# A change to a kernel

A Trainium2 kernel in Tile for eight cores. Each change is traced through the code before it is run; then its result is given, and at the end why.

## The inputs

From the reference program:

~~~python
D_MODEL = 1024
BATCH = 1
SEQ = 1024
DEPTH = 1
CHUNK = 64
D_MIX = D_MODEL
A_HEADS = 8
A_HEAD_DIM = 64
A_WIDTH = A_HEADS * A_HEAD_DIM
IDX_HEADS = 8
IDX_DIM = 32
TOPK_MAX = 256
B_HEADS = 4
B_KEY_DIM = 64
B_VAL_DIM = 128
B_WIDTH = B_HEADS * B_VAL_DIM
B_KEY_WIDTH = B_HEADS * B_KEY_DIM
GATE_RANK = 16
GATE_NORMALIZER = 16.0
N_BUCKETS = 32
MAX_DISTANCE = 128
D_FF = ((8 * D_MODEL + 3 * 256 - 1) // (3 * 256)) * 256
EPS = 1e-6
NEG = -1e30
SPLIT_SIZES = (
    A_WIDTH, A_WIDTH, A_WIDTH,
    IDX_HEADS * IDX_DIM, IDX_DIM, IDX_HEADS,
    B_KEY_WIDTH, B_KEY_WIDTH, B_WIDTH,
    GATE_RANK, B_WIDTH,
)
D_IN = sum(SPLIT_SIZES)
kernel_name = "hymba_dsa_gla_streaming_block"
_drawn_inputs = setup_float32
def setup_float32(seed: int = 0) -> dict:
    key = jax.random.key(0)
    ks = jax.random.split(key, 16)
    f32 = jnp.float32
    nrm = lambda k, shape, s: jax.random.normal(k, shape, f32) * s
    return {
        "x": nrm(ks[0], (BATCH, SEQ, D_MODEL), 1.0),
        "norm_mix": 1.0 + nrm(ks[1], (DEPTH, D_MODEL), 0.02),
        "w_in": nrm(ks[2], (DEPTH, D_MODEL, D_IN), D_MODEL ** -0.5),
        "w_gate_up": nrm(ks[3], (DEPTH, GATE_RANK, B_KEY_WIDTH), GATE_RANK ** -0.5),
        "b_gate": nrm(ks[4], (DEPTH, B_KEY_WIDTH), 0.01),
        "gla_norm": 1.0 + nrm(ks[5], (DEPTH, B_WIDTH), 0.02),
        "w_out": nrm(ks[6], (DEPTH, D_MIX, D_MODEL), D_MIX ** -0.5),
        "rel_bias": nrm(ks[7], (N_BUCKETS, A_HEADS), 0.2),
        "norm_ffn": 1.0 + nrm(ks[8], (DEPTH, D_MODEL), 0.02),
        "w_ffn_gate": nrm(ks[9], (DEPTH, D_MODEL, D_FF), D_MODEL ** -0.5),
        "w_ffn_up": nrm(ks[10], (DEPTH, D_MODEL, D_FF), D_MODEL ** -0.5),
        "w_ffn_down": nrm(ks[11], (DEPTH, D_FF, D_MODEL), D_FF ** -0.5),
        "norm_final": 1.0 + nrm(ks[12], (D_MODEL,), 0.02),
    }
def setup_float32(seed=0):
    import zlib
    import numpy as np
    out = dict(_drawn_inputs(seed))
    spreads = {}
    factors = {'b_gate': 8.0, 'gla_norm': 6.463, 'rel_bias': 4.689, 'norm_ffn': 4.352, 'norm_final': 2.89}
    for name, (base, spread) in spreads.items():
        noise = np.random.default_rng([zlib.crc32(name.encode()), seed]).standard_normal(out[name].shape)
        drawn = base * np.exp(spread * noise) if base else spread * noise
        out[name] = __import__('jax').numpy.asarray(drawn.astype(out[name].dtype))
    for name, factor in factors.items():
        out[name] = (out[name] * factor).astype(out[name].dtype)
    return out
def setup_inputs():
    return {k: jnp.asarray(v).astype(jnp.bfloat16) for k, v in setup_float32(0).items()}
~~~

## The kernel

This version passes the check below. Parts that the changes do not touch are left out, as marked.

~~~python
import math
from contextlib import ExitStack
import ml_dtypes
import numpy as np
import concourse.bass as bass
import concourse.tile as tile
from concourse import mybir
from concourse.libnrt import PhysicalAddress, get_dma_mask_from_physical, logical_to_physical_core_id
F32 = mybir.dt.float32
BF = mybir.dt.bfloat16
AF = mybir.ActivationFunctionType
ALU = mybir.AluOpType
AX = mybir.AxisListType
PSUM = bass.MemoryType.PSUM
NEG = -1e30
GROUP = [list(range(8))]
EPS = 1e-6
C_QA, C_KA, C_VA, C_QI, C_KI, C_WI, C_QB, C_KB, C_VB, C_GD, C_OG, C_END = (
    0, 512, 1024, 1536, 1792, 1824, 1832, 2088, 2344, 2856, 2872, 3384)
def input_shard_spec():
    return {"x": (None, ("core_a", "core_b", "hbm"), None)}
def _bucket(rel):
    n = np.abs(rel)
    nf = np.maximum(n, 1).astype(np.float32)
    large = 8 + (np.log(nf / np.float32(8)) / np.float32(math.log(16)) * np.float32(8)).astype(np.int32)
    return np.where(rel > 0, 16, 0) + np.where(n < 8, n, np.minimum(large, 15))
NR = 7
def _tables():
    rel = np.arange(384) - 255
    b = _bucket(rel)
    oh = np.zeros((32, 384), np.float32)
    oh[b, np.arange(384)] += 1.0
    oh[15, :] -= 1.0
    ident = np.concatenate([np.eye(128), np.eye(128)[::-1]], axis=1).astype(np.float32)
    fl = np.zeros((8, 128, 88), np.float32)
    w = 3.0 ** -np.arange(1, NR + 2)
    step = np.stack([w, -2.0 * w], 1)
    steps = np.concatenate([step, np.stack([w, -w], 1)[:NR], step[1:] - step[:-1]]).reshape(-1)
    for r in range(8):
        fl[r, :, 68:76] = np.where(np.arange(8) < 7 - r, NEG, 0.0)
        fl[r, :, :r] = 1.0
        for half in range(2):
            rows = slice(64 * half, 64 * half + 64)
            n = 128 * r + 64 * half + 64
            up = math.sqrt((n - 256) / 256) if n > 256 else 0.0
            dn = math.sqrt(255 / (n - 255)) if n > 256 else 0.0
            fl[r, rows, 8] = 1.0 / n
            fl[r, rows, 9] = 1.00001 / n
            width, dn = (up + dn) * 1.0002, dn * 1.0001
            fl[r, rows, 13], fl[r, rows, 14] = -dn + width / 3, dn - 2 * width / 3
            fl[r, rows, 24:24 + 2 * (3 * NR + 1)] = width * steps
            fl[r, rows, 12] = 3e38 if n > 256 else -1e29
        fl[r, :, 16], fl[r, :, 17] = 1.0, -1.0
        fl[r, :, 80:88] = np.arange(8)
    j = np.arange(1024)
    tie = np.stack([-(j // 256) * 256.0, -(j % 256) * 1.0]).astype(np.float32) * np.float32(2.0 ** -60)
    bf = lambda a: a.astype(ml_dtypes.bfloat16)
    return bf(oh), bf(ident), fl, bf(tie)
def kernel(tc, ins, outs):
    nc = tc.nc
    oh_np, id_np, fl_np, tie_np = _tables()
    oh_d = nc.inline_tensor(oh_np, name="oh_const")
    id_d = nc.inline_tensor(id_np, name="id_const")
    fl_d = nc.inline_tensor(fl_np, name="fl_const")
    tie_d = nc.inline_tensor(tie_np, name="tie_const")
    w_in = ins["w_in"]
    V, S, G, T, SP = nc.vector, nc.scalar, nc.gpsimd, nc.tensor, nc.sync
    with ExitStack() as es:
        pool = es.enter_context(tc.tile_pool(name="p", bufs=1))
        wk2 = es.enter_context(tc.tile_pool(name="wk2", bufs=2))
        big = es.enter_context(tc.tile_pool(name="big", bufs=1))
        psa = es.enter_context(tc.tile_pool(name="psa", bufs=2, space=PSUM))
        psb = es.enter_context(tc.tile_pool(name="psb", bufs=4, space=PSUM))
        dram = es.enter_context(tc.tile_pool(name="dr", bufs=1, space=bass.MemoryType.DRAM))
        E_ = mybir.EngineType
        es.enter_context(tc.manual_schedule(engines={E_.PE, E_.Activation, E_.DVE, E_.Pool, E_.SP}))
        def sb(shape, dt, name):
            return pool.tile(shape, dt, name=name)
        def pa(name="pa"):
            return psa.tile([128, 1024], F32, name=name, tag="pa")
        def pb(name="pb"):
            return psb.tile([128, 512], F32, name=name, tag="pb")
        def pt(name="pt"):
            return psb.tile([128, 512], F32, name=name, tag="pb")[:].bitcast(BF).rearrange("p (k r) -> p k r", k=8)
        done = []
        def after(later, earlier):
            tc.add_manual_dep(later.ins, earlier.ins.name, mybir.DependencyInfo(mybir.DependencyClass.Sync, mybir.DependencyReason.DATA), reason="load order")
# ... lines 88 to 93 left out
        def rt(reg, shape, dt, name, at=None):
            n = 1
            for d in shape[1:]:
                n *= d
            nbytes = (n * (4 if dt == F32 else 2) + 31) // 32 * 32
            if at is not None:
                return big.tile(shape, dt, name=name, offset=at)
            t_ = big.tile(shape, dt, name=name, offset=cur[reg])
            cur[reg] += nbytes
            assert cur[reg] <= lim[reg], (reg, name, cur[reg] - lim[reg])
            return t_
        def load(out, in_, lag=4):
            d_ = SP.dma_start(out=out, in_=in_)
            if len(done) >= lag:
                after(d_, done[-lag])
            done.append(d_)
            return d_
        def small(out, in_):
            return SP.dma_start(out=out, in_=in_)
        woff = [A0]
        def win(c0, c1, name):
            n = c1 - c0
            t_ = big.tile([128, 8, n], BF, name=name, offset=woff[0])
            woff[0] += (8 * n * 2 + 31) // 32 * 32
            return t_, w_in[0, :, c0:c1].rearrange("(k p) c -> p k c", p=128)
        wz = sb([128, 512], BF, "wz")
        V.memset(wz[:].bitcast(F32), 0.0)
        def keep_hot(n, dst, dep=None):
            for i in range(n):
                m_ = T.matmul(dst, lhsT=wz[:, 0:128], rhs=wz[:], start=True, stop=True)
                if dep is not None and i == 0:
                    after(m_, dep)
        hot0 = pb("hot0")
        pid_t = T.partition_id()
        keep_hot(3, hot0[:])
        warm = sb([1, 2], F32, "warm")
        V.memset(warm[:, 0:1], 1.0)
        S.activation(out=warm[:, 1:2], in_=warm[:, 0:1], func=AF.Softplus)
        ident = sb([128, 128], BF, "ident")
        small(ident[:], id_d[:, 0:128])
        xt = sb([128, 1024], BF, "xt")
        small(xt[:], ins["x"][0, :, :])
        g8 = sb([8, 128], BF, "g8")
        small(g8[:], ins["norm_mix"][0, :].rearrange("(k p) -> k p", k=8))
        w_idx, src = win(C_QI, C_QB, "w_idx")
        small(w_idx[:], src)
        gx = sb([8, 128], BF, "gx")
        small(gx[0:8, :], ins["norm_ffn"][0, :].rearrange("(k p) -> k p", k=8))
        w_gd, src = win(C_GD, C_OG, "w_gd")
        small(w_gd[:], src)
        wgu = sb([16, 256], BF, "wgu")
        small(wgu[:], ins["w_gate_up"][0, :, :])
        bgt = sb([1, 256], BF, "bgt")
        small(bgt[:], ins["b_gate"][0:1, :])
        oht = rt("B", [32, 384], BF, "oht")
        small(oht[:], oh_d[:, :])
        rbt = sb([32, 8], BF, "rbt")
        small(rbt[:], ins["rel_bias"][:, :])
        flip_ = sb([128, 128], BF, "flip_")
        small(flip_[:], id_d[:, 128:256])
        tiet = sb([2, 1024], BF, "tiet")
        small(tiet[:], tie_d[:, :])
        vmt = sb([128, 1024], BF, "vmt")
        cft = sb([128, 385], F32, "cft")
        w_b, src_b = win(C_QB, C_VB, "w_b")
        load(w_b[:, 0:4, :], src_b[:, 0:4, :])
        flt = sb([128, 88], F32, "flt")
        SP.dma_start(out=flt[:], in_=fl_d[bass.ds(SP.partition_id(), 1), :, :].rearrange("o p c -> (o p) c"))
        c16 = sb([128, 128], F32, "c16")
        def tables():
            G.tensor_copy(out=vmt[:].rearrange("p (j c) -> p j c", j=8), in_=flt[:, 68:76].unsqueeze(2).to_broadcast([128, 8, 128]))
            G.memset(vmt[0:64, 960:1024], NEG)
            G.memset(c16[:], -1.0 / 16)
            G.memset(cft[:, 384:385], -1.0 / 16)
            G.affine_select(out=cft[:, 0:128], in_=c16[:], pattern=[[1, 128]], base=0, channel_multiplier=-1, compare_op=ALU.is_ge, fill=0.0)
            G.affine_select(out=cft[:, 256:384], in_=c16[:], pattern=[[-1, 128]], base=-1, channel_multiplier=1, compare_op=ALU.is_ge, fill=0.0)
            G.tensor_copy(out=cft[:, 128:256], in_=cft[:, 0:128])
            G.tensor_scalar(out=cft[0:64, 128:256], in0=cft[0:64, 0:128], scalar1=1.0 / 16, scalar2=None, op0=ALU.add)
        kbuf = rt("C", [128, 15, 4, 128], BF, "kbuf")
        VB0 = cur["C"]
        vbuf = rt("C", [128, 15, 512], BF, "vbuf")
        kib = rt("C", [128, 15, 128], BF, "kib")
        nb = rt("D", [128, 8, 256], BF, "nb")
# ... lines 177 to 183 left out
        V.memset(onesf[:], 1.0)
        ones2 = sb([2, 128], BF, "ones2")
        V.memset(ones2[:], 1.0)
        pid_v = V.partition_id()
        V.memset(kib[:, 0:7, :].bitcast(F32), 0.0)
        V.memset(qz[:].bitcast(F32), 0.0)
        G.memset(kbuf[:, 0:7, :, :].bitcast(F32), 0.0)
        G.memset(vbuf[:, 0:7, :].bitcast(F32), 0.0)
        def rstd_of(ss, n, name, eng=V, mul=1.0):
            r_ = sb(list(ss.shape), F32, name + "_r")
            eng.tensor_scalar(out=r_[:], in0=ss, scalar1=n * EPS, scalar2=mul, op0=ALU.add, op1=ALU.mult)
            G.tensor_tensor(out=r_[:], in0=r_[:], in1=epsn[:, 0:1].to_broadcast(list(ss.shape)), op=ALU.pow)
            return r_
        p1 = [pt(), pt()]
        pgT = pa()[:].bitcast(BF)
        T.transpose(pgT[:, 0:8], g8[:], ident[0:8, 0:8])
        for k in range(8):
            T.transpose(p1[k // 4][:, k % 4, :], xt[:, k * 128:(k + 1) * 128], ident[:])
        sq = rt("B", [128, 1024], BF, "sq")
        ss0 = sb([128, 1], F32, "ss0")
        S.activation(out=sq[:], in_=xt[:], func=AF.Square, accum_out=ss0[:])
        gT = sb([128, 8], F32, "gT")
        V.tensor_copy(out=gT[:], in_=pgT[:, 0:8])
        xT = rt("B", [128, 8, 128], BF, "xT")
        def scale_g(q):
            V.tensor_tensor(out=xT[:, 4 * q:4 * q + 4, :], in0=p1[q][:, 0:4, :], in1=gT[:, 4 * q:4 * q + 4].unsqueeze(2).to_broadcast([128, 4, 128]), op=ALU.mult)
        scale_g(0)
        r0 = rstd_of(ss0[:], 1024, "r0")
        scale_g(1)
        dg = sb([128, 128], F32, "dg")
        V.tensor_scalar(out=dg[:], in0=ident[:], scalar1=r0[:, 0:1], scalar2=32.0, op0=ALU.mult, op1=ALU.mult)
        V.tensor_scalar(out=r0[:], in0=r0[:], scalar1=32.0, scalar2=None, op0=ALU.mult)
        hot0 = pb("hot0")
        keep_hot(2, hot0[:])
        pk = pb()
        for k in range(8):
            for c in range(4):
                T.matmul(pk[32 * c:32 * c + 32, 0:128], lhsT=w_idx[:, k, 256:288], rhs=xT[:, k, :], start=(k == 0), stop=(k == 7), tile_position=(0, 32 * c))
        prb = pb()
        T.matmul(prb[:, 0:128], lhsT=onesf[:], rhs=dg[:], start=True, stop=True)
        rb = sb([128, 128], F32, "rb")
        S.copy(out=rb[:], in_=prb[:, 0:128])
        kis = rt("B", [128, 128], BF, "kis")
        V.tensor_tensor(out=kis[:], in0=pk[:, 0:128], in1=rb[:], op=ALU.mult)
        dmy = sb([128, 4], F32, "dmy")
        S.copy(out=dmy[:, 0:1], in_=kis[:, 0:1])
        S.copy(out=dmy[:, 1:2], in_=dmy[:, 0:1])
        gate2 = S.copy(out=dmy[:, 2:3], in_=dmy[:, 1:2])
        after(load(w_b[:, 4:8, :], src_b[:, 4:8, :]), gate2)
        w_vb, src = win(C_VB, C_GD, "w_vb")
        for kk in (0, 4):
            load(w_vb[:, kk:kk + 4, :], src[:, kk:kk + 4, :])
        with tc.collective(replica_groups=GROUP, shared_outs=[kib[:, 7:15, :]], sems=1) as cc:
            (rs,) = cc.sems
            cc.remote_dma_broadcast_einops(kib[:, 7:15, :], kis[:], remote_sem=rs, repeat="R p f -> S p R f")
            hT = rt("B", [128, 8, 128], BF, "hT")
            G.tensor_tensor(out=hT[:], in0=xT[:], in1=rb[:].unsqueeze(1).to_broadcast([128, 8, 128]), op=ALU.mult)
            pq = pa()
            for t in range(2):
                for k in range(8):
                    T.matmul(pq[:, t * 128:(t + 1) * 128], lhsT=w_idx[:, k, t * 128:(t + 1) * 128], rhs=xT[:, k, :], start=(k == 0), stop=(k == 7))
            for k in range(8):
                T.matmul(pq[:, 256:264], lhsT=xT[:, k, :], rhs=w_idx[:, k, 288:296], start=(k == 0), stop=(k == 7))
            T.transpose(pgT[:, 8:16], gx[:], ident[0:8, 0:8])
            gxT = sb([128, 8], F32, "gxT")
            S.copy(out=gxT[:], in_=pgT[:, 8:16])
            tables()
            pgd = pb()
            for k in range(8):
                T.matmul(pgd[0:16, 0:128], lhsT=w_gd[:, k, :], rhs=xT[:, k, :], start=(k == 0), stop=(k == 7))
            pn = pb()
            T.matmul(pn[0:8, 0:384], lhsT=rbt[:], rhs=oht[:], start=True, stop=True)
            nbs = sb([8, 384], BF, "nbs")
            S.copy(out=nbs[:], in_=pn[0:8, 0:384])
# ... lines 258 to 262 left out
            V.tensor_tensor(out=gd[:], in0=pgd[0:16, 0:128], in1=rb[0:16, :], op=ALU.mult)
            pz = pb()
            T.matmul(pz[:, 0:256], lhsT=gd[:], rhs=wgu[:], start=True, stop=False)
            T.matmul(pz[:, 0:256], lhsT=ones2[0:1, :], rhs=bgt[:], start=False, stop=True)
            sp = rt("B", [128, 256], F32, "sp")
            V.tensor_copy(out=qT2[:, :, 64:128], in_=qT[:, :, 64:128])
            wi = sb([128, 2, 2, 4], F32, "wi")
            V.tensor_scalar(out=wi[:], in0=pq[:, 256:264].rearrange("p (t j) -> p t j", t=2).unsqueeze(1).to_broadcast([128, 2, 2, 4]),
                            scalar1=r0[:, 0:1], scalar2=r0[:, 0:1], op0=ALU.mult, op1=ALU.mult)
            dw = rt("B", [128, 8, 128], BF, "dw")
            for h in range(4, 8):
                S.activation(out=dw[:, h, :], in_=ident[:], func=AF.Copy, scale=wi[:, 0, h // 4, h % 4:h % 4 + 1])
            S.activation(out=sp[:], in_=pz[:, 0:256], func=AF.Softplus, scale=-1.0)
            nbd = dram.tile([8, 384], BF, name="nbd")
            SP.dma_start(out=nbd[:], in_=nbs[:])
            w_k, src = win(C_KA, C_VA, "w_k")
            for kk in (0, 4):
                load(w_k[:, kk:kk + 4, :], src[:, kk:kk + 4, :])
            nbv = nbd[:]
            skew = bass.AP(nbv.tensor, nbv.offset, [[1, 128], [384, 8], [1, 256]])
            SP.dma_start(out=nb[:], in_=skew)
            w_v, src = win(C_VA, C_QI, "w_v")
            for kk in (0, 4):
                load(w_v[:, kk:kk + 4, :], src[:, kk:kk + 4, :])
            w_q, src = win(C_QA, C_KA, "w_q")
            for kk in (0, 4):
                load(w_q[:, kk:kk + 4, :], src[:, kk:kk + 4, :])
            w_og, src = win(C_OG, C_END, "w_og")
            for kk in (0, 4):
                load(w_og[:, kk:kk + 4, :], src[:, kk:kk + 4, :])
            cc.wait_inc(rs, 16, acquire=[kib[:, 7:15, :]])
        kwin = rt("B", [128, 8, 128], BF, "kwin")
        V.tensor_copy(out=kwin[:], in_=kib[:, bass.ds(pid_v, 8), :])
        for h in range(4):
            V.tensor_scalar(out=dw[:, h, :], in0=ident[:], scalar1=wi[:, 0, h // 4, h % 4:h % 4 + 1], scalar2=None, op0=ALU.mult)
        hot0 = pb("hot0")
        keep_hot(3, hot0[:])
        x_ = [pb("x_"), pb("x_")]
        units = [(c, t, j) for c in range(2) for t in range(2) for j in range(4)]
        rls = [None] * 16
        rsum = sb([128, 16], F32, "rsum")
        rsw = sb([128, 16], F32, "rsw")
        def qk_pair(u):
            if u % 6 == 4:
                dst = [pb("pd")[:], pb("pd")[:]]
                if u == 4:
                    keep_hot(2, dst[0])
            else:
                d2 = pa("pd")
                dst = [d2[:, 0:512], d2[:, 512:1024]]
            for i in range(2):
                c, t, j = units[u + i]
                js = slice(32 * j, 32 * j + 32)
                kw = kwin[js, c * 4:c * 4 + 4, :].rearrange("p s k -> p (s k)")
                d_ = dst[i]
                if c == 0:
                    T.matmul(d_, lhsT=qT[js, t, :], rhs=kw, start=True, stop=True, tile_position=(32 * j, 0))
                else:
                    T.matmul(d_[:, 0:448], lhsT=qT[js, t, :], rhs=kw[:, 0:448], start=True, stop=True, tile_position=(32 * j, 0))
                    T.matmul(d_[:, 448:512], lhsT=qT2[js, t, :], rhs=kw[:, 448:512], start=True, stop=True, tile_position=(32 * j, 0))
            for i in range(2):
                rls[u + i] = rt("D", [128, 512], BF, f"rl{u + i}", at=D1 + ((u + i) % 8) * 1024)
                if (u % 6, i) in ((0, 0), (0, 1), (4, 0)):
                    S.activation(out=rls[u + i][:], in_=dst[i], func=AF.Relu, accum_out=rsum[:, u + i:u + i + 1])
                else:
                    V.tensor_scalar(out=rls[u + i][:], in0=dst[i], scalar1=0.0, scalar2=None, op0=ALU.max, op1=ALU.add, accum_out=rsum[:, u + i:u + i + 1])
        def add_unit(u):
            c, t, j = units[u]
            T.matmul(x_[c][:], lhsT=dw[:, 4 * t + j, :], rhs=rls[u][:], start=False, stop=(t == 1 and j == 3))
        ed = rt("B", [128, 256], F32, "ed")
        eb = rt("B", [128, 256], F32, "eb")
        ec = rt("B", [128, 256], F32, "ec")
        en = rt("B", [128, 256], F32, "en")
        dc = sb([128, 2], F32, "dc")
        qk_pair(0)
        qk_pair(2)
        for c in range(2):
            T.matmul(x_[c][:], lhsT=ones2[:], rhs=tiet[:, c * 512:(c + 1) * 512], start=True, stop=False)
        qk_pair(4)
        for q, a_ in ([], [0, 2]), ([6], [1, 3]), ([8, 10], [4, 5, 6, 7]), ([12, 14], range(8, 16)):
            for u in q:
                qk_pair(u)
            for u in a_:
                add_unit(u)
        s12 = sb([128, 4], F32, "s12")
        jv = rt("D", [128, 1024], BF, "jv", at=D1 + 8320)
        ja = rt("D", [128, 1024], BF, "ja", at=D1 + 10368)
        xs = rt("E", [128, 1024], F32, "xs")
        me = sb([128, 2], F32, "me")
        mm = sb([128, 2], F32, "mm")
        def stats(c):
            S.activation(out=ja[:, c * 512:(c + 1) * 512], in_=x_[c][:], func=AF.Square, accum_out=s12[:, 2 + c:3 + c])
        def to_sbuf(c):
            cs = slice(c * 512, (c + 1) * 512)
            V.tensor_tensor(out=xs[:, cs], in0=x_[c][:], in1=vmt[:, cs], op=ALU.add)
        stats(0)
        to_sbuf(0)
        V.tensor_tensor_reduce(out=rsw[:], in0=rsum[:], in1=wi[:].rearrange("p c t j -> p (c t j)"), op0=ALU.mult, op1=ALU.add, scale=1.0, scalar=0.0, accum_out=s12[:, 0:1])
        stats(1)
        sg_ = sb([128, 1], F32, "sg_")
# ... lines 363 to 370 left out
        cB = sb([128, 1], F32, "cB")
        S.activation(out=dmy[:, 3:4], in_=dmy[:, 2:3], func=AF.Exp, scale=0.0)
        V.tensor_tensor(out=me[:, 0:1], in0=s12[:, 0:1], in1=flt[:, 8:9], op=ALU.mult)
        V.tensor_tensor(out=sg_[:], in0=me[:, 0:1], in1=me[:, 0:1], op=ALU.mult)
        V.tensor_scalar(out=mm[:], in0=flt[:, 16:18], scalar1=me[:, 0:1], scalar2=None, op0=ALU.mult)
        V.scalar_tensor_tensor(out=me[:, 1:2], in0=s12[:, 2:3], scalar=s12[:, 3:4], in1=flt[:, 9:10], op0=ALU.add, op1=ALU.mult)
        V.tensor_scalar(out=sg_[:], in0=me[:, 1:2], scalar1=sg_[:, 0:1], scalar2=0.0, op0=ALU.subtract, op1=ALU.max)
        G.tensor_tensor(out=sg_[:], in0=sg_[:], in1=epsn[:, 1:2], op=ALU.pow)
        to_sbuf(1)
        V.scalar_tensor_tensor(out=tb[:], in0=flt[:, 13:15], scalar=sg_[:, 0:1], in1=mm[:], op0=ALU.mult, op1=ALU.add)
        V.tensor_scalar(out=wrr[:].rearrange("p n c -> p (n c)"), in0=flt[:, 24:24 + 2 * (3 * NR + 1)], scalar1=sg_[:, 0:1], scalar2=None, op0=ALU.mult)
        pc = pa("pc")
        T.matmul(pc[:, 0:256], lhsT=cft[:, 256:384], rhs=sp[:], start=True, stop=True)
        for t in range(2):
            T.matmul(pc[:, 768 + t:769 + t], lhsT=sp[:, t * 128:(t + 1) * 128], rhs=cft[:, 384:385], start=True, stop=True)
        T.matmul(pc[:, 256:512], lhsT=cft[:, 0:128], rhs=sp[:], start=True, stop=True)
        T.matmul(pc[:, 512:768], lhsT=cft[:, 128:256], rhs=sp[:], start=True, stop=True)
        def proj(w, n, out):
            for k in range(8):
                T.matmul(out, lhsT=hT[:, k, :], rhs=w[:, k, 0:n], start=(k == 0), stop=(k == 7))
        def projT(w, out):
            for t in range(4):
                for k in range(8):
                    T.matmul(out[:, t * 128:(t + 1) * 128], lhsT=w[:, k, t * 128:(t + 1) * 128], rhs=hT[:, k, :], start=(k == 0), stop=(k == 7))
        def h_pre():
            st_["qk"], st_["vb"] = pb(), pb()
            proj(w_b, 512, st_["qk"][:])
            proj(w_vb, 512, st_["vb"][:])
        def h0():
            S.activation(out=ed[:], in_=pc[:, 0:256], func=AF.Exp)
            S.activation(out=dc[:], in_=pc[:, 768:770], func=AF.Exp)
            S.activation(out=eb[:], in_=pc[:, 256:512], func=AF.Exp)
            G.tensor_copy(out=sts[:, 256:258], in_=dc[:])
            G.tensor_tensor(out=sts[:, 258:260], in0=dc[:], in1=sts[:, 256:258], op=ALU.subtract)
            st_["k"] = pb()
            projT(w_k, st_["k"])
        def h1():
            S.copy(out=kb[:], in_=st_["qk"][:, 256:512])
            S.mul(out=qb[:], in_=st_["qk"][:, 0:256], mul=0.125)
            S.activation(out=ec[:], in_=pc[:, 512:768], func=AF.Exp)
            G.tensor_tensor(out=kd[:], in0=kb[:], in1=ed[:], op=ALU.mult)
            G.tensor_tensor(out=g4[:, 0, :], in0=qb[:], in1=eb[:], op=ALU.mult)
        def h2():
            S.copy(out=vb[:], in_=st_["vb"][:])
            G.tensor_tensor(out=g4[:, 1, :], in0=qb[:], in1=ec[:], op=ALU.mult)
            pS = pb()
            st_["S"] = pS
            for h in range(4):
                T.matmul(pS[(h % 2) * 64:(h % 2) * 64 + 64, (h // 2) * 128:(h // 2) * 128 + 128], lhsT=kd[:, h * 64:(h + 1) * 64], rhs=vb[:, h * 128:(h + 1) * 128], start=True, stop=True)
            st_["v"] = pb()
            proj(w_v, 512, st_["v"][:])
        def h3():
            S.copy(out=sts[:, 0:256], in_=st_["S"][:, 0:256])
            S.copy(out=ks[:], in_=st_["k"][:].rearrange("p (t r) -> p t r", t=4))
            st_["q"] = pb()
            projT(w_q, st_["q"])
        def q_half(half):
            S.mul(out=qz[:].rearrange("p (t e) r -> p t e r", e=2)[half * 64:(half + 1) * 64, :, half, :],
                  in_=st_["q"][half * 64:(half + 1) * 64, :].rearrange("p (t r) -> p t r", t=4), mul=0.125)
        def h4():
            st_["vs"] = S.copy(out=vs[:], in_=st_["v"][:])
            S.activation(out=en[:], in_=pc[:, 512:768], func=AF.Exp, scale=-1.0)
            st_["og"] = pb()
            proj(w_og, 512, st_["og"][:])
        def h5():
            q_half(0)
            q_half(1)
            p5 = pt()
            st_["p5"] = p5
            for a in range(3):
                for t in range(2):
                    T.transpose(p5[:, a * 2 + t, :], g4[:, a, t * 128:(t + 1) * 128], ident[:])
        def h6():
            pass
        def h_end():
            S.copy(out=gz[:], in_=st_["p5"][:, 0:6, :].rearrange("p (a t) r -> p a t r", a=3))
            st_["att"] = pa()
            for h in range(4):
                o_ = (h % 2) * 512 + (h // 2) * 128
                e = slice((h % 2) * 64, (h % 2) * 64 + 64)
                T.matmul(st_["att"][:, o_:o_ + 128], lhsT=gz[e, 2, h // 2, :], rhs=gz[e, 1, h // 2, :], start=True, stop=True, tile_position=((h % 2) * 64, 0))
            S.copy(out=att0[:].rearrange("p (t e) r -> p t e r", e=2), in_=st_["att"][:].rearrange("p (e x) -> p e x", e=2)[:, :, 0:256].rearrange("p e (t r) -> p t e r", t=2))
            S.activation(out=oe[:], in_=st_["og"][:], func=AF.Tanh, scale=0.5)
            S.copy(out=og[:], in_=st_["og"][:])
# ... lines 455 to 469 left out
        def probe(i):
            st_["probe"] = V.tensor_scalar(out=jv[:], in0=xs[:], scalar1=tb[:, 0:1], scalar2=None, op0=ALU.is_ge, op1=ALU.add, accum_out=cA[:])
            S.activation(out=ja[:], in_=xs[:], func=AF.Sign, bias=tb[:, 1:2], accum_out=cB[:])
        base = [sb([128, 2], F32, f"base{i}") for i in range(2)]
        def rounds(i, hook):
            probe(i)
            (G if i < 4 else V).tensor_tensor(out=base[i % 2][:], in0=tb[:], in1=wd[:, i, :], op=ALU.add)
            if hook:
                hook()
            if i >= 4:
                keep_hot(5, hot2[:, 0:512], st_["probe"])
            V.tensor_scalar(out=pa_[:], in0=cA[:], scalar1=255.5, scalar2=None, op0=ALU.is_ge)
            V.scalar_tensor_tensor(out=pb_[:], in0=cB[:], scalar=-512.5, in1=pa_[:], op0=ALU.is_ge, op1=ALU.add)
            V.scalar_tensor_tensor(out=tb[:], in0=ws[:, i, :], scalar=pb_[:, 0:1], in1=base[i % 2][:], op0=ALU.mult, op1=ALU.add)
        hot2 = pa("hot2")
        h_pre()
        KV = [kbuf[:, 7:15, :, :], vbuf[:, 7:15, :]]
# ... lines 487 to 528 left out
        V.scalar_tensor_tensor(out=hi[:, 0:1], in0=wr[:, NR, 0:1], scalar=3.5, in1=tb[:, 0:1], op0=ALU.mult, op1=ALU.add)
        V.tensor_scalar(out=hi[:, 1:2], in0=hi[:, 0:1], scalar1=-1.0, scalar2=None, op0=ALU.mult)
        st_["cnt"] = V.tensor_scalar(out=jv[:], in0=xs[:], scalar1=hi[:, 0:1], scalar2=2.0 * NEG, op0=ALU.is_gt, op1=ALU.mult)
        S.activation(out=ja[:], in_=xs[:], func=AF.Sign, bias=hi[:, 1:2], accum_out=cnt[:])
# ... lines 533 to 538 left out
        G.tensor_scalar(out=ix[:], in0=cnt[:], scalar1=-0.5, scalar2=-257.0, op0=ALU.mult, op1=ALU.add)
        G.tensor_scalar(out=ix[:], in0=ix[:], scalar1=0.0, scalar2=7.0, op0=ALU.max, op1=ALU.min)
        G.tensor_scalar(out=oh8[:], in0=flt[:, 80:88], scalar1=ix[:, 0:1], scalar2=4.0 * NEG, op0=ALU.is_lt, op1=ALU.mult)
        G.affine_select(out=att[:], in_=att0[:], pattern=[[0, 4], [1, 128]], base=0, channel_multiplier=-1, compare_op=ALU.is_ge, fill=0.0)
        G.tensor_scalar(out=oe[:], in0=oe[:], scalar1=1.0, scalar2=None, op0=ALU.add)
        G.tensor_tensor(out=og[:], in0=oe[:], in1=og[:], op=ALU.mult)
        def gla_state(pq_):
            for t in range(2):
                for j in range(7):
                    T.matmul(pq_[:, t * 128:(t + 1) * 128], lhsT=dcj[:, 2 * j + t, :], rhs=str_[:, j, t * 128:(t + 1) * 128], start=(j == 0), stop=(j == 6))
            for e in range(2):
                er = slice(e * 64, e * 64 + 64)
                S.copy(out=stb[:].rearrange("p (t e) v -> p t e v", e=2)[er, :, e, :], in_=pq_[er, 0:256].rearrange("p (t v) -> p t v", t=2))
        def gla_out(pob):
            for h in range(4):
                T.matmul(pob[:, h * 128:(h + 1) * 128], lhsT=att[:, h, :], rhs=vb[:, h * 128:(h + 1) * 128], start=True, stop=False)
                T.matmul(pob[:, h * 128:(h + 1) * 128], lhsT=gz[:, 0, h // 2, :], rhs=stb[:, h, :], start=False, stop=True)
            S.copy(out=obs[:], in_=pob[:])
            G.tensor_tensor(out=og[:], in0=obs[:], in1=og[:], op=ALU.mult)
            G.tensor_tensor(out=og[:], in0=og[:], in1=glg[:], op=ALU.mult)
        def gla_norm():
            for h in range(4):
                S.activation(out=ja[:, h * 128:(h + 1) * 128], in_=obs[:, h * 128:(h + 1) * 128], func=AF.Square, accum_out=oss[:, h:h + 1])
            orr = rstd_of(oss[:], 128, "orr", G, 1.0 / 32)
            G.tensor_tensor(out=oab[:, 512:1024].rearrange("p (h d) -> p h d", h=4), in0=og[:].rearrange("p (h d) -> p h d", h=4),
                            in1=orr[:].unsqueeze(2).to_broadcast([128, 4, 128]), op=ALU.mult)
        hot3 = pb("hot3")
        lgs, prs = [None] * 8, [None] * 8
        def logits(h):
            ps = pa()
            lgs[h] = ps
            for c in range(2):
                T.matmul(ps[:, c * 512:(c + 1) * 512], lhsT=qz[:, h, :], rhs=kbuf[:, bass.ds(pid_t + 4 * c, 4), h // 2, :], start=True, stop=(c == 0))
            T.matmul(ps[:, 768:1024], lhsT=flip_[:], rhs=nb[:, h, :], start=False, stop=True)
# ... lines 573 to 577 left out
        V.tensor_tensor(out=t2[:], in0=jv[:], in1=xs[:], op=ALU.add)
        m8 = sb([128, 8], F32, "m8")
        keep_hot(5, hot3[:], V.max(out=m8[:], in_=t2[:]))
        V.tensor_tensor_reduce(out=oh8[:], in0=oh8[:], in1=m8[:], op0=ALU.add, op1=ALU.max, scale=1.0, scalar=4.0 * NEG, accum_out=thr[:])
        V.tensor_scalar(out=thr[:], in0=thr[:], scalar1=-1e29, scalar2=flt[:, 12:13], op0=ALU.max, op1=ALU.min)
        madd = rt("E", [128, 1024], BF, "madd")
        V.tensor_scalar(out=madd[:], in0=xs[:], scalar1=thr[:, 0:1], scalar2=NEG, op0=ALU.is_lt, op1=ALU.mult)
# ... lines 585 to 587 left out
        po, pm = pb("po"), [pb("pm"), pb("pm")]
        pp = pt()
        def masked_max(h):
            ps = lgs[h]
            V.tensor_tensor_reduce(out=ps[:], in0=ps[:], in1=madd[:], op0=ALU.add, op1=ALU.min, scale=-1.0, scalar=3e38, accum_out=mx[:, h:h + 1])
        def exps(h):
            prs[h] = rt("D", [128, 1024], BF, f"pr{h}", at=D1 + (h % 2) * 2048)
            S.activation(out=prs[h][:], in_=lgs[h][:], func=AF.Exp, bias=mx[:, h:h + 1], scale=-1.0, accum_out=den[:, h:h + 1])
        pps = [pp] * 8
        def flip_p(h):
            if h == 7:
                p7 = pa()[:].bitcast(BF).rearrange("p (k r) -> p k r", k=16)
                pps[7] = p7[:, 0:8, :]
            for s in range(8):
                T.transpose(pps[h][:, s, :], prs[h][:, s * 128:(s + 1) * 128], ident[:])
        def evac_p(h):
            prT = wk2.tile([128, 8, 128], BF, name="prT")
            V.tensor_copy(out=prT[:], in_=pps[h][:])
            return prT
        def weighted(h, prT):
            for s in range(8):
                T.matmul(po[:, h * 64:(h + 1) * 64], lhsT=prT[:, s, :], rhs=vbuf[:, bass.ds(pid_t + s, 1), h * 64:(h + 1) * 64], start=(s == 0), stop=(s == 7))
        def heads_out(h0, h1):
            V.tensor_tensor(out=oab[:, h0 * 64:h1 * 64].rearrange("p (h d) -> p h d", d=64), in0=po[:, h0 * 64:h1 * 64].rearrange("p (h d) -> p h d", d=64),
                            in1=rden[:, h0:h1].unsqueeze(2).to_broadcast([128, h1 - h0, 64]), op=ALU.mult)
        def o_flip(ks_, dst):
            for i, k in enumerate(ks_):
                T.transpose(dst[:, i, :], oab[:, k * 128:(k + 1) * 128], ident[:])
        oTs = [None] * 8
        def o_evac(ks_, src):
            t_ = sb([128, len(ks_), 128], BF, f"oT{ks_[0]}")
            S.copy(out=t_[:], in_=src[:, 0:len(ks_), :])
            for i, k in enumerate(ks_):
                oTs[k] = t_[:, i, :]
        def x_in():
            for c in range(2):
                T.matmul(pm[c][:], lhsT=ident[:], rhs=xt[:, c * 512:(c + 1) * 512], start=True, stop=False)
        def o_mm1(c, ks_, last=False):
            for k in ks_:
                T.matmul(pm[c][:], lhsT=oTs[k], rhs=w_o[:, k, c * 512:(c + 1) * 512], start=False, stop=(last and k == ks_[-1]))
        def o_mm(ks_):
            o_mm1(0, ks_)
            o_mm1(1, ks_)
        pm1t = pm[1][:].bitcast(BF).rearrange("p (k r) -> p k r", k=8)
        masked_max(0)
        masked_max(1)
        exps(0)
        prT = [None] * 8
        for h in range(7):
            exps(h + 1)
# ... lines 638 to 644 left out
            if h < 6:
                masked_max(h + 2)
            prT[h] = evac_p(h)
            if 0 < h < 6:
                weighted(h - 1, prT[h - 1])
            if h == 5:
                V.reciprocal(out=rden[:, 0:4], in_=den[:, 0:4])
                heads_out(0, 4)
            if h == 2:
                o_flip([4, 5, 6, 7], pm1t)
            if h == 3:
                x_in()
            if 4 <= h < 6:
                o_mm([h])
        px = pa("px")
        px = px[:].bitcast(BF).rearrange("p (k r) -> p k r", k=16)
        o_flip([0, 1], px)
        o_evac([0, 1], px)
        flip_p(7)
        V.reciprocal(out=rden[:, 4:8], in_=den[:, 4:8])
        prT[7] = evac_p(7)
        o_mm([6])
        weighted(5, prT[5])
        weighted(6, prT[6])
        weighted(7, prT[7])
        heads_out(4, 8)
        o_mm([7])
        o_flip([2, 3], pp)
        o_evac([2, 3], pp)
        o_mm([0, 1])
        o_mm1(0, [2, 3], True)
        o_mm1(1, [2, 3], True)
        cur["D"] = D1
        ss1 = sb([128, 2], F32, "ss1")
        x1 = rt("D", [128, 1024], F32, "x1")
        h2 = rt("D", [128, 1024], BF, "h2")
        h2T = [rt("D", [128, 4, 128], BF, f"h2T{c}") for c in range(2)]
        pph = [pp, pa()[:].bitcast(BF).rearrange("p (k r) -> p k r", k=16)]
        def square(c):
            S.activation(out=vmt[:, c * 512:(c + 1) * 512], in_=pm[c][:], func=AF.Square, accum_out=ss1[:, c:c + 1])
        def to_flip(c):
            cs = slice(c * 512, (c + 1) * 512)
            (S.copy if c else V.tensor_copy)(out=h2[:, cs], in_=pm[c][:])
            for k in range(4):
                T.transpose(pph[c][:, k, :], h2[:, (4 * c + k) * 128:(4 * c + k + 1) * 128], ident[:])
        def scale_h2(c):
            V.tensor_tensor(out=h2T[c][:], in0=pph[c][:, 0:4, :], in1=gxT[:, 4 * c:4 * c + 4].unsqueeze(2).to_broadcast([128, 4, 128]), op=ALU.mult)
        keep_hot(1, po[:])
        to_flip(0)
        keep_hot(1, po[:])
        to_flip(1)
        scale_h2(0)
        scale_h2(1)
        square(1)
        square(0)
        V.tensor_tensor(out=ss1[:, 0:1], in0=ss1[:, 0:1], in1=ss1[:, 1:2], op=ALU.add)
        r1 = rstd_of(ss1[:, 0:1], 1024, "r1")
        V.tensor_scalar(out=r1[:], in0=r1[:], scalar1=32.0, scalar2=None, op0=ALU.mult)
        S.activation(out=dmy[:, 3:4], in_=r1[:], func=AF.Silu)
        for c in range(2):
            V.tensor_copy(out=x1[:, c * 512:(c + 1) * 512], in_=pm[c][:])
        gut, wdt = [], []
        cur["B"] = B0
        cur["E"] = D0 + 19456
        for c in range(11):
            w_ = rt("A" if c < 4 else "B" if c < 10 else "E", [128, 8, 512], BF, f"gu{c}")
            load(w_[:, :, 0:256], ins["w_ffn_gate"][0, :, c * 256:(c + 1) * 256].rearrange("(k p) c -> p k c", p=128), lag=4)
            load(w_[:, :, 256:512], ins["w_ffn_up"][0, :, c * 256:(c + 1) * 256].rearrange("(k p) c -> p k c", p=128), lag=4)
            gut.append(w_)
        for c in range(11):
            d_ = big.tile([128, 2, 1024], BF, name=f"wd{c}", offset=C0 + c * 4096)
            load(d_[:], ins["w_ffn_down"][0, c * 256:(c + 1) * 256, :].rearrange("(k p) c -> p k c", p=128), lag=4)
            wdt.append(d_)
        aT = rt("D", [128, 22, 128], BF, "aT")
        acts = [None] * 11
        def flip(c):
            p8 = pt()
            for f in range(2):
                T.transpose(p8[:, f, :], acts[c][:, f * 128:(f + 1) * 128], ident[:])
            S.copy(out=aT[:, 2 * c:2 * c + 2, :], in_=p8[:, 0:2, :])
        for c in range(11):
            pg = pb()
            for k in range(8):
                T.matmul(pg[:], lhsT=h2T[k // 4][:, k % 4, :], rhs=gut[c][:, k, :], start=(k == 0), stop=(k == 7))
            if c:
                flip(c - 1)
            sg = wk2.tile([128, 256], F32, name="sg")
            S.activation(out=sg[:], in_=pg[:, 0:256], func=AF.Silu, scale=r1[:, 0:1])
            acts[c] = wk2.tile([128, 256], BF, name="act")
            V.scalar_tensor_tensor(out=acts[c][:], in0=pg[:, 256:512], scalar=r1[:, 0:1], in1=sg[:], op0=ALU.mult, op1=ALU.mult)
        S.activation(out=dmy[:, 2:3], in_=dmy[:, 3:4], func=AF.Sqrt, scale=0.0)
        cols = [(0, 512), (512, 768), (768, 1024)]
        py = [pb("py")[:], pb("py")[:, 0:256], pa("py")[:, 0:256]]
        def down(c, f):
            T.matmul(py[c], lhsT=aT[:, f, :], rhs=wdt[f // 2][:, f % 2, cols[c][0]:cols[c][1]], start=(f == 0), stop=(f == 21))
        cur["A"] = A0
        ya = rt("A", [128, 8, 1024], BF, "ya")
        ra = rt("A", [128, 8], F32, "ra")
        grp = [(0, 1), (1, 2), (2, 4), (4, 6), (6, 8)]
        yo = [rt("A", [128, b_ - a_, 1024], BF, f"yo{a_}") for a_, b_ in grp]
        x2 = rt("A", [128, 1024], F32, "x2")
        ym = [rt("A", [128, b_ - a_], BF, f"ym{a_}") for a_, b_ in cols]
        nlb = rt("A", [128, 1024], BF, "nlb")
        G.memset(ya[:].bitcast(F32), 0.0)
        G.memset(ra[:], 0.0)
        small(nlb[:], ins["norm_final"][:].partition_broadcast(128))
        es2 = ExitStack()
        cc = es2.enter_context(tc.collective(replica_groups=GROUP, shared_outs=[ya[:], ra[:]], sems=1))
        (rs,) = cc.sems
        def send(pairs, last):
            for arm in tc.SwitchCoreId([E_.Pool]):
                rank, node = arm.logical % 8, arm.node_id_4
                phys = [logical_to_physical_core_id(arm.logical - rank + q, node, trn_type="TRN2") for q in range(8)]
                to0 = [get_dma_mask_from_physical(p_, phys[0]) for p_ in phys]
                dst = PhysicalAddress.from_phys(phys[0])
                for out, in_ in pairs:
                    cc.remote_dma(out(rank), in_, remote_sem=rs, pid=dst.pnc, routing_id=dst.rid, dma_engine_mask=to0[rank])
                if last and rank == 0:
                    cc.wait_inc(rs, 4 * sum(bin(m_).count("1") for m_ in to0), acquire=[ya[:], ra[:]])
        def slot(c):
            return lambda q: ya[:, q, cols[c][0]:cols[c][1]]
        ss2 = sb([128, 4], F32, "ss2")
        def residual(c):
            cs = slice(*cols[c])
            V.tensor_tensor(out=x2[:, cs], in0=py[c], in1=x1[:, cs], op=ALU.add)
            S.activation(out=vmt[:, cs], in_=x2[:, cs], func=AF.Square, accum_out=ss2[:, c:c + 1])
            V.tensor_tensor(out=ym[c][:], in0=x2[:, cs], in1=nlb[:, cs], op=ALU.mult)
        for f in range(14):
            if f == 10:
                flip(10)
            for c in range(3):
                down(c, f)
        for c in range(3):
            for f in range(14, 22):
                down(c, f)
        residual(0)
        residual(1)
        V.tensor_scalar(out=ss2[:, 3:4], in0=ss2[:, 0:1], scalar1=1.0 / 1024, scalar2=EPS, op0=ALU.mult, op1=ALU.add)
        V.scalar_tensor_tensor(out=ss2[:, 3:4], in0=ss2[:, 1:2], scalar=1.0 / 1024, in1=ss2[:, 3:4], op0=ALU.mult, op1=ALU.add)
        send([(slot(0), ym[0][:]), (slot(1), ym[1][:])], False)
        residual(2)
        r2 = sb([128, 1], F32, "r2")
        S.activation(out=r2[:], in_=ss2[:, 2:3], func=AF.Sqrt, scale=1.0 / 1024, bias=ss2[:, 3:4])
        V.reciprocal(out=r2[:], in_=r2[:])
        send([(slot(2), ym[2][:]), (lambda q: ra[:, q:q + 1], r2[:])], True)
        es2.close()
        o_v = outs[0][0, :, :].rearrange("(r p) f -> p r f", r=8)
        for g, (a_, b_) in enumerate(grp):
            for t in range(a_, b_):
                i = t - a_
                if t in (1, 3, 7):
                    S.activation(out=yo[g][:, i, :], in_=ya[:, t, :], func=AF.Copy, scale=ra[:, t:t + 1])
                else:
                    V.tensor_scalar(out=yo[g][:, i, :], in0=ya[:, t, :], scalar1=ra[:, t:t + 1], scalar2=None, op0=ALU.mult)
            SP.dma_start(out=o_v[:, a_:b_, :], in_=yo[g][:])
~~~

## The check

Each version is built for the chip and then run in the instruction-level simulator with its race detector on. The run must end, and the outputs must be finite and agree with the reference within bounds. A version can fail by a data race, a semaphore race, a deadlock, NaN or inf, wrong values, a read of memory that it has not written, or a refusal by the build. The simulator fills memory that was never written with NaN and refuses most reads of bytes that still belong to an earlier tile. Tile gives a tile its slot at its first write; tiles of one tag take their slots in the order in which the code first writes them, while other ready work may be reordered; a deadlock over slots is found when the kernel is built.

## Change 1, to the kernel above

~~~diff
--- before.py
+++ after.py
@@ -52,17 +52,14 @@
             fl[r, rows, 12] = 3e38 if n > 256 else -1e29
         fl[r, :, 16], fl[r, :, 17] = 1.0, -1.0
         fl[r, :, 80:88] = np.arange(8)
-    j = np.arange(1024)
-    tie = np.stack([-(j // 256) * 256.0, -(j % 256) * 1.0]).astype(np.float32) * np.float32(2.0 ** -60)
     bf = lambda a: a.astype(ml_dtypes.bfloat16)
-    return bf(oh), bf(ident), fl, bf(tie)
+    return bf(oh), bf(ident), fl
 def kernel(tc, ins, outs):
     nc = tc.nc
-    oh_np, id_np, fl_np, tie_np = _tables()
+    oh_np, id_np, fl_np = _tables()
     oh_d = nc.inline_tensor(oh_np, name="oh_const")
     id_d = nc.inline_tensor(id_np, name="id_const")
     fl_d = nc.inline_tensor(fl_np, name="fl_const")
-    tie_d = nc.inline_tensor(tie_np, name="tie_const")
     w_in = ins["w_in"]
     V, S, G, T, SP = nc.vector, nc.scalar, nc.gpsimd, nc.tensor, nc.sync
     with ExitStack() as es:
@@ -141,6 +138,8 @@
         small(gx[0:8, :], ins["norm_ffn"][0, :].rearrange("(k p) -> k p", k=8))
         w_gd, src = win(C_GD, C_OG, "w_gd")
         small(w_gd[:], src)
+        w_b, src_b = win(C_QB, C_VB, "w_b")
+        load(w_b[:, 0:4, :], src_b[:, 0:4, :])
         wgu = sb([16, 256], BF, "wgu")
         small(wgu[:], ins["w_gate_up"][0, :, :])
         bgt = sb([1, 256], BF, "bgt")
@@ -151,17 +150,15 @@
         small(rbt[:], ins["rel_bias"][:, :])
         flip_ = sb([128, 128], BF, "flip_")
         small(flip_[:], id_d[:, 128:256])
-        tiet = sb([2, 1024], BF, "tiet")
-        small(tiet[:], tie_d[:, :])
-        vmt = sb([128, 1024], BF, "vmt")
+        vmt = rt("E", [128, 1024], F32, "vmt")
         cft = sb([128, 385], F32, "cft")
-        w_b, src_b = win(C_QB, C_VB, "w_b")
-        load(w_b[:, 0:4, :], src_b[:, 0:4, :])
         flt = sb([128, 88], F32, "flt")
         SP.dma_start(out=flt[:], in_=fl_d[bass.ds(SP.partition_id(), 1), :, :].rearrange("o p c -> (o p) c"))
         c16 = sb([128, 128], F32, "c16")
         def tables():
-            G.tensor_copy(out=vmt[:].rearrange("p (j c) -> p j c", j=8), in_=flt[:, 68:76].unsqueeze(2).to_broadcast([128, 8, 128]))
+            G.iota(vmt[:], pattern=[[1, 1024]], base=0, channel_multiplier=0, allow_small_or_imprecise_dtypes=True)
+            G.tensor_scalar(out=vmt[:], in0=vmt[:], scalar1=-2.0 ** -60, scalar2=None, op0=ALU.mult)
+            G.tensor_tensor(out=vmt[:].rearrange("p (j c) -> p j c", j=8), in0=vmt[:].rearrange("p (j c) -> p j c", j=8), in1=flt[:, 68:76].unsqueeze(2).to_broadcast([128, 8, 128]), op=ALU.add)
             G.memset(vmt[0:64, 960:1024], NEG)
             G.memset(c16[:], -1.0 / 16)
             G.memset(cft[:, 384:385], -1.0 / 16)
@@ -201,6 +198,7 @@
             T.transpose(p1[k // 4][:, k % 4, :], xt[:, k * 128:(k + 1) * 128], ident[:])
         sq = rt("B", [128, 1024], BF, "sq")
         ss0 = sb([128, 1], F32, "ss0")
+        scr = sb([128, 1024], BF, "scr")
         S.activation(out=sq[:], in_=xt[:], func=AF.Square, accum_out=ss0[:])
         gT = sb([128, 8], F32, "gT")
         V.tensor_copy(out=gT[:], in_=pgT[:, 0:8])
@@ -296,7 +294,7 @@
         for h in range(4):
             V.tensor_scalar(out=dw[:, h, :], in0=ident[:], scalar1=wi[:, 0, h // 4, h % 4:h % 4 + 1], scalar2=None, op0=ALU.mult)
         hot0 = pb("hot0")
-        keep_hot(3, hot0[:])
+        keep_hot(2, hot0[:])
         x_ = [pb("x_"), pb("x_")]
         units = [(c, t, j) for c in range(2) for t in range(2) for j in range(4)]
         rls = [None] * 16
@@ -306,7 +304,7 @@
             if u % 6 == 4:
                 dst = [pb("pd")[:], pb("pd")[:]]
                 if u == 4:
-                    keep_hot(2, dst[0])
+                    keep_hot(1, dst[0])
             else:
                 d2 = pa("pd")
                 dst = [d2[:, 0:512], d2[:, 512:1024]]
@@ -328,7 +326,7 @@
                     V.tensor_scalar(out=rls[u + i][:], in0=dst[i], scalar1=0.0, scalar2=None, op0=ALU.max, op1=ALU.add, accum_out=rsum[:, u + i:u + i + 1])
         def add_unit(u):
             c, t, j = units[u]
-            T.matmul(x_[c][:], lhsT=dw[:, 4 * t + j, :], rhs=rls[u][:], start=False, stop=(t == 1 and j == 3))
+            T.matmul(x_[c][:], lhsT=dw[:, 4 * t + j, :], rhs=rls[u][:], start=(t == 0 and j == 0), stop=(t == 1 and j == 3))
         ed = rt("B", [128, 256], F32, "ed")
         eb = rt("B", [128, 256], F32, "eb")
         ec = rt("B", [128, 256], F32, "ec")
@@ -336,8 +334,6 @@
         dc = sb([128, 2], F32, "dc")
         qk_pair(0)
         qk_pair(2)
-        for c in range(2):
-            T.matmul(x_[c][:], lhsT=ones2[:], rhs=tiet[:, c * 512:(c + 1) * 512], start=True, stop=False)
         qk_pair(4)
         for q, a_ in ([], [0, 2]), ([6], [1, 3]), ([8, 10], [4, 5, 6, 7]), ([12, 14], range(8, 16)):
             for u in q:
@@ -347,7 +343,7 @@
         s12 = sb([128, 4], F32, "s12")
         jv = rt("D", [128, 1024], BF, "jv", at=D1 + 8320)
         ja = rt("D", [128, 1024], BF, "ja", at=D1 + 10368)
-        xs = rt("E", [128, 1024], F32, "xs")
+        xs = vmt
         me = sb([128, 2], F32, "me")
         mm = sb([128, 2], F32, "mm")
         def stats(c):
@@ -656,6 +652,7 @@
                 x_in()
             if 4 <= h < 6:
                 o_mm([h])
+        weighted(5, prT[5])
         px = pa("px")
         px = px[:].bitcast(BF).rearrange("p (k r) -> p k r", k=16)
         o_flip([0, 1], px)
@@ -663,9 +660,8 @@
         flip_p(7)
         V.reciprocal(out=rden[:, 4:8], in_=den[:, 4:8])
         prT[7] = evac_p(7)
+        weighted(6, prT[6])
         o_mm([6])
-        weighted(5, prT[5])
-        weighted(6, prT[6])
         weighted(7, prT[7])
         heads_out(4, 8)
         o_mm([7])
@@ -681,7 +677,7 @@
         h2T = [rt("D", [128, 4, 128], BF, f"h2T{c}") for c in range(2)]
         pph = [pp, pa()[:].bitcast(BF).rearrange("p (k r) -> p k r", k=16)]
         def square(c):
-            S.activation(out=vmt[:, c * 512:(c + 1) * 512], in_=pm[c][:], func=AF.Square, accum_out=ss1[:, c:c + 1])
+            S.activation(out=scr[:, c * 512:(c + 1) * 512], in_=pm[c][:], func=AF.Square, accum_out=ss1[:, c:c + 1])
         def to_flip(c):
             cs = slice(c * 512, (c + 1) * 512)
             (S.copy if c else V.tensor_copy)(out=h2[:, cs], in_=pm[c][:])
@@ -733,8 +729,8 @@
             acts[c] = wk2.tile([128, 256], BF, name="act")
             V.scalar_tensor_tensor(out=acts[c][:], in0=pg[:, 256:512], scalar=r1[:, 0:1], in1=sg[:], op0=ALU.mult, op1=ALU.mult)
         S.activation(out=dmy[:, 2:3], in_=dmy[:, 3:4], func=AF.Sqrt, scale=0.0)
-        cols = [(0, 512), (512, 768), (768, 1024)]
-        py = [pb("py")[:], pb("py")[:, 0:256], pa("py")[:, 0:256]]
+        cols = [(0, 512), (512, 896), (896, 1024)]
+        py = [pb("py")[:], pb("py")[:, 0:384], pa("py")[:, 0:128]]
         def down(c, f):
             T.matmul(py[c], lhsT=aT[:, f, :], rhs=wdt[f // 2][:, f % 2, cols[c][0]:cols[c][1]], start=(f == 0), stop=(f == 21))
         cur["A"] = A0
@@ -767,8 +763,9 @@
         def residual(c):
             cs = slice(*cols[c])
             V.tensor_tensor(out=x2[:, cs], in0=py[c], in1=x1[:, cs], op=ALU.add)
-            S.activation(out=vmt[:, cs], in_=x2[:, cs], func=AF.Square, accum_out=ss2[:, c:c + 1])
-            V.tensor_tensor(out=ym[c][:], in0=x2[:, cs], in1=nlb[:, cs], op=ALU.mult)
+            S.activation(out=scr[:, cs], in_=x2[:, cs], func=AF.Square, accum_out=ss2[:, c:c + 1])
+        def gain(c, eng):
+            eng.tensor_tensor(out=ym[c][:], in0=x2[:, slice(*cols[c])], in1=nlb[:, slice(*cols[c])], op=ALU.mult)
         for f in range(14):
             if f == 10:
                 flip(10)
@@ -778,15 +775,18 @@
             for f in range(14, 22):
                 down(c, f)
         residual(0)
+        gain(0, V)
         residual(1)
+        send([(slot(0), ym[0][:])], False)
+        gain(1, G)
+        residual(2)
         V.tensor_scalar(out=ss2[:, 3:4], in0=ss2[:, 0:1], scalar1=1.0 / 1024, scalar2=EPS, op0=ALU.mult, op1=ALU.add)
         V.scalar_tensor_tensor(out=ss2[:, 3:4], in0=ss2[:, 1:2], scalar=1.0 / 1024, in1=ss2[:, 3:4], op0=ALU.mult, op1=ALU.add)
-        send([(slot(0), ym[0][:]), (slot(1), ym[1][:])], False)
-        residual(2)
+        gain(2, V)
         r2 = sb([128, 1], F32, "r2")
         S.activation(out=r2[:], in_=ss2[:, 2:3], func=AF.Sqrt, scale=1.0 / 1024, bias=ss2[:, 3:4])
         V.reciprocal(out=r2[:], in_=r2[:])
-        send([(slot(2), ym[2][:]), (lambda q: ra[:, q:q + 1], r2[:])], True)
+        send([(slot(2), ym[2][:]), (lambda q: ra[:, q:q + 1], r2[:]), (slot(1), ym[1][:])], True)
         es2.close()
         o_v = outs[0][0, :, :].rearrange("(r p) f -> p r f", r=8)
         for g, (a_, b_) in enumerate(grp):
~~~

### Trace

1. The hunks in order.
- `_tables` and `tie_d` lose the tie constant.
- `w_b` and its first half load move ahead of `wgu`.
- `tiet` goes. `vmt` becomes an F32 tile of region "E" (4096 B).
- `tables()` builds `vmt` with iota, scale and add on GpSimd.
- A new pool tile `scr` is added (2048 B).
- Two `keep_hot` counts drop by one.
- `add_unit` takes `start=(t == 0 and j == 0)`, and the tie matmuls into `x_` go.
- `xs = vmt`.
- `weighted(5)` and `weighted(6)` are issued earlier.
- `square` and `residual` write `scr`.
- `cols` becomes 512/384/128, with `py` views to match.
- `gain` is split from `residual`; the sends become one pair and then three pairs.

2. Constants. `_tables()` returns three arrays and three names are unpacked. The `fl` layout is unchanged. No printed line names `tie_d` or `tiet` any more.

3. `w_b` move. Does its address change? `win` advances `woff[0]` only for `w_idx`, `w_gd`, `w_b`, `w_vb` and so on, and that sequence is unchanged; `wgu`, `bgt`, `oht`, `rbt` and `flip_` do not call it. `done` is empty at the first `load` in both versions, so no lag dependency differs. `src_b` is still bound before `load(w_b[:, 4:8, :], src_b[:, 4:8, :])`. Closed.

4. Building `vmt`. Each GpSimd operand is in SBUF, as the Trainium skill's PSUM page requires. Iota writes all 1024 columns before the scale reads them; `flt` comes from its DMA. The add reads and writes one pattern, and each Q7 core stays on its own 16 partitions, so the skill's warning about cores running ahead of each other is not met. The memset of rows 0:64, columns 960:1024 comes last. Values: j = 0 gives 0, j = 512 gives -2^-51, j = 1023 gives -1023·2^-60, all exact in F32. On rank 0 the first seven blocks get NEG and absorb the tie; on rank 7 none does. The F32 output with `allow_small_or_imprecise_dtypes=True` is asked for explicitly, and integers to 1023 are exact.

5. Does the tie still work when added at the end? Before, PSUM began at -j·2^-60 and eight scores were added. Now `to_sbuf` computes `x_[c] + vmt`. A score of exactly 0 becomes -j·2^-60 in both; a score of ordinary size absorbs it in both. `stats` squares `x_` without the tie, a difference near 1e-30. Masked entries are about -1e30 instead of its bf16 rounding, still below the -1e29 bound on `thr`. Closed by the arithmetic.

6. `xs = vmt` in place. `to_sbuf(0)` has output columns 0:512 equal to in1 columns 0:512, the same dtype and step; `to_sbuf(1)` is the same at 512:1024. The Vector page's two-port hazard concerns shifted overlap of a single-source op; this is an exact overlap in a two-input op, one input from PSUM. No printed line reads the mask after `to_sbuf`; probes, `t2` and `madd` want the summed values. Both scratch uses of the old `vmt` now name `scr`.

7. Space. The pool loses `vmt` 2048 B and `tiet` 2048 B and gains `scr` 2048 B. "E" gains 4096 B for `vmt` and loses 4096 B for `xs`, so its total is equal. Does the earlier first write meet another tile's bytes in "E"? The start of "E" is in the left-out lines 88 to 93. Within "E" the cursor forbids overlap, and the printed `at=` tiles end at D1 + 12416, as before. `gu10`, placed after `cur["E"] = D0 + 19456`, follows the last `xs` reader, as it did. The base cannot be checked further.

8. Accumulation flags. For c = 0 the issue order is 0, 2, 1, 3, 4 to 7: u = 0 has t = 0, j = 0 and starts, u = 7 stops. For c = 1 it is 8 to 15: u = 8 starts, u = 15 stops. A start matmul covers all 512 columns and 128 partitions, so the bank's bits are cleared and every element overwritten before any accumulation. Each `x_` owns one bank, so no start clears the other group.

9. Slots of "pb" (four). First writes are now `hot0`, `pd` and `pd` at u = 4, `x_[0]` at `add_unit(0)`, `pd` and `pd` at u = 10, `x_[1]` at `add_unit(8)`. Can this cycle? The first four fill four slots. At u = 10 two are needed: `hot0` is finished, and the u = 4 pair is freed by the relus into `rls[4]` and `rls[5]`, which need no later PE work. `x_[1]` takes the remaining freed slot. `rls[8..11]` reuse the bytes of `rls[0..3]`, already added; `rls[12..15]` reuse 4..7, added in the preceding trip. Then `qk` and `vb` of `h_pre` take two more as the u = 10 pair is relu'd. No circular wait.

10. `keep_hot`. One matmul still gives `dst[0]` a write, and the real matmul overwrites with start=True. No semaphore count written in the kernel includes these.

11. `weighted` order. `prT` has two slots: `prT[7]` reuses that of `prT[5]`. `weighted(5)` now precedes `evac_p(7)` in the code, so the release is earlier. `weighted(6)` reads `prT[6]`, evacuated in trip h = 6, before `flip_p(7)` is traced. Each head's columns of `po` finish before the next head's start clears the bank's bits; `heads_out(4, 8)` still follows `weighted(7)`. `o_mm([6])` touches `pm` only, and its operands are unaffected. Closed.

12. Columns. 512 + 384 + 128 = 1024. `py[1]` is 384 wide and `py[2]` is 128 wide, each inside one bank; `down` slices 512:896 and 896:1024 match. `ym` totals 1024 + 768 + 256 = 2048 B, as before, all multiples of 32. `slot(c)` and `ym[c]` widths agree, and the three slots cover all of `ya[:, q, :]`.

13. Who writes `ym`? `gain(0, V)` precedes the first send; `gain(1, G)` and `gain(2, V)` precede the second. Each `x2` slice is written by its own `residual`, and `nlb` by its DMA. Does the Pool-written `ym[1]` race with a DMA issued from Pool? Issue order alone would not suffice, but Tile derives the RAW edge from the tile access and generates the semaphore; the send names `ym[1][:]` as its source. `gain(1)` waits on V only, and the first send has no wait for arrival.

14. Wait count. Each sender makes 1 + 3 = 4 remote DMAs; before it was 2 + 2. The constant `4 * sum(...)` still equals the full count, so it passes only after all four from all ranks have landed. The slots are disjoint, so the changed order among them is harmless.

15. `ss2`. Column 3 is computed after ScalarE wrote columns 0 and 1, through tracked reads; column 2 comes from `residual(2)` before the Sqrt. The three squared sums still cover 1024 columns once. `scr` is written only by ScalarE and never read.

16. Weighing. No step led to a failure. The riskiest access is the early write of `vmt` in "E", then summed in place; equal region totals and the identical in/out slice in `to_sbuf` close what is printed, leaving only the unprinted base of "E". The second risk, the GpSimd-made `ym[1]`, closes with the source named in the send and the count of four. The forecast is a pass.

Verdict before the run: it passes the check (chance of passing: 85 in 100).

### Result

The version passed the check.

## Why change 1 passed

A near version deadlocked:

~~~text
concourse.bass_interp.DeadlockException: Deadlock detected!
Tile gu10_1093 (needed by I-1094, InstDMACopy from kernel.py::103) is waiting for a slot of tag 'offset=167936 bytes=8192 bufs=1 align_bytes=32' of pool 'big' (bufs=1); live tiles on the bytes of that tag's free slots: vmt_148.
If tiles on the same bytes must be live at the same time, give one of them other bytes, for example with offset= or a larger ring window.
Core 0, ins I-1095, InstDMACopy from kernel.py::103 deadlocked waiting for instruction I-1094, InstDMACopy from kernel.py::103 to start in instruction I-1095
[cut]
~~~

From that version to this one:

~~~diff
--- before.py
+++ after.py
@@ -199,4 +199,5 @@
         sq = rt("B", [128, 1024], BF, "sq")
         ss0 = sb([128, 1], F32, "ss0")
+        scr = sb([128, 1024], BF, "scr")
         S.activation(out=sq[:], in_=xt[:], func=AF.Square, accum_out=ss0[:])
         gT = sb([128, 8], F32, "gT")
@@ -677,5 +678,5 @@
         pph = [pp, pa()[:].bitcast(BF).rearrange("p (k r) -> p k r", k=16)]
         def square(c):
-            S.activation(out=vmt[:, c * 512:(c + 1) * 512], in_=pm[c][:], func=AF.Square, accum_out=ss1[:, c:c + 1])
+            S.activation(out=scr[:, c * 512:(c + 1) * 512], in_=pm[c][:], func=AF.Square, accum_out=ss1[:, c:c + 1])
         def to_flip(c):
             cs = slice(c * 512, (c + 1) * 512)
@@ -763,5 +764,5 @@
             cs = slice(*cols[c])
             V.tensor_tensor(out=x2[:, cs], in0=py[c], in1=x1[:, cs], op=ALU.add)
-            S.activation(out=vmt[:, cs], in_=x2[:, cs], func=AF.Square, accum_out=ss2[:, c:c + 1])
+            S.activation(out=scr[:, cs], in_=x2[:, cs], func=AF.Square, accum_out=ss2[:, c:c + 1])
         def gain(c, eng):
             eng.tensor_tensor(out=ym[c][:], in0=x2[:, slice(*cols[c])], in1=nlb[:, slice(*cols[c])], op=ALU.mult)
~~~

The easiest place to break is the lifetime of `vmt` once it lies in region "E". The message shows that `gu10` (tag 'offset=167936 bytes=8192') shares bytes with `vmt_148`; the code puts it there through `cur["E"] = D0 + 19456`. In the near version `residual` still wrote its squares to `vmt[:, cs]`.

That closes a cycle: the `gu10` load I-1094 waits for `vmt`; `vmt` stays live until `residual`; `residual` adds `py[c]`, which comes from `down`, then `aT`, `acts[10]`, and the matmuls that read `gut[10]`. I-1095 waits for I-1094 to start. The message names the load and the live tile; the rest of the cycle is read from the code.

The line that prevents it is `S.activation(out=scr[:, cs], ...)`, with `scr = sb([128, 1024], BF, "scr")` in pool "p". The printed uses of `vmt`, under that name or `xs`, now precede the `gu10` load, the last being the `madd` line, so its bytes can be released. Before the change, `vmt` was itself an `sb` tile, outside pool "big", which protected the same scratch write.

The rule, from the message: a tile waits while another tile is live on its bytes. The near version yields no program.

On a chip. No chip run of this version is shown, and a pass in the simulator leaves that open.

The trace in hindsight. Steps 6 and 7 decided it: both scratch uses moved to `scr`, and `gu10` "follows the last `xs` reader". The cycle through `residual` was not drawn.

Step 7 is false in "Within "E" the cursor forbids overlap": `cur["E"]` is reset to D0 + 19456, and the message shows `gu10` on `vmt`'s bytes. Only the ended lifetime protects them.

Step 13 is false in "`gain(1)` waits on V only": it also reads `nlb`, written by a DMA from SP.

Step 7 rested on the left-out base of "E". The pass settles, for the simulator, that doubt, the slot order of step 9 and the count of four in step 14.

To carry over. When a tile is moved from another pool into a region whose bytes a later tile reuses, list every later read and write of it, scratch outputs included, and check that none depends on the tile that reuses the bytes.
